# A change to a kernel

A Trainium2 kernel in Tile. Each change is traced through the code before it is run; then its result is given, and at the end why.

## The inputs

From the reference program:

~~~python
D_MODEL = 1024
BATCH = 1
SEQ = 512
DEPTH = 2
N_A = DEPTH // 2
N_B = DEPTH - N_A
CONV_WIDTH = 31
N_HEADS = 8
HEAD_DIM = 64
V_DIM = 2 * HEAD_DIM
QK_WIDTH = 2 * N_HEADS * HEAD_DIM
V_WIDTH = N_HEADS * V_DIM
N_BUCKETS = 32
MAX_DISTANCE = 128
Q_BLOCK = 128
N_EXPERTS = 16
N_GROUPS = 4
EXPERTS_PER_GROUP = N_EXPERTS // N_GROUPS
TOP_K = 2
D_EXPERT = 512
ALPHA = (2.0 * DEPTH) ** 0.25
BETA = (8.0 * DEPTH) ** -0.25
LN_EPS = 1e-5
kernel_name = "yoco_conformer_diffattn_grouped_moe"
_drawn_inputs = setup_inputs
def setup_inputs(seed: int = 0) -> dict:
    key = jax.random.key(seed)
    ks = jax.random.split(key, 32)
    nrm = jax.random.normal
    D, f32 = D_MODEL, jnp.float32
    w_kv_k = nrm(ks[9], (D, QK_WIDTH), f32) * D ** -0.5
    w_kv_v = nrm(ks[10], (D, V_WIDTH), f32) * D ** -0.5 * BETA
    return {
        "x": nrm(ks[0], (BATCH, SEQ, D), f32),
        "a_w_pw1": nrm(ks[1], (N_A, D, 2 * D), f32) * D ** -0.5,
        "a_b_pw1": 0.02 * nrm(ks[2], (N_A, 2 * D), f32),
        "a_w_dw": nrm(ks[3], (N_A, CONV_WIDTH, D), f32) * CONV_WIDTH ** -0.5,
        "a_b_dw": 0.02 * nrm(ks[4], (N_A, D), f32),
        "a_ln_g": 1.0 + 0.02 * nrm(ks[5], (N_A, D), f32),
        "a_ln_b": 0.02 * nrm(ks[6], (N_A, D), f32),
        "a_w_pw2": nrm(ks[7], (N_A, D, D), f32) * D ** -0.5 * BETA,
        "a_b_pw2": 0.02 * nrm(ks[8], (N_A, D), f32),
        "w_kv": jnp.concatenate([w_kv_k, w_kv_v], axis=1),
        "b_w_q": nrm(ks[11], (N_B, D, QK_WIDTH), f32) * D ** -0.5,
        "b_lambda": 0.1 * nrm(ks[12], (N_B, 4, HEAD_DIM), f32),
        "b_subln_g": 1.0 + 0.02 * nrm(ks[13], (N_B, V_DIM), f32),
        "b_w_o": nrm(ks[14], (N_B, V_WIDTH, D), f32) * V_WIDTH ** -0.5 * BETA,
        "rel_bias": 0.5 * nrm(ks[15], (N_BUCKETS, N_HEADS), f32),
        "ln_mix_g": 1.0 + 0.02 * nrm(ks[16], (DEPTH, D), f32),
        "ln_mix_b": 0.02 * nrm(ks[17], (DEPTH, D), f32),
        "ln_ffn_g": 1.0 + 0.02 * nrm(ks[18], (DEPTH, D), f32),
        "ln_ffn_b": 0.02 * nrm(ks[19], (DEPTH, D), f32),
        "router_w": nrm(ks[20], (D, N_EXPERTS), f32) * D ** -0.5,
        "router_bias": 0.01 * nrm(ks[21], (N_EXPERTS,), f32),
        "moe_w_gate": nrm(ks[22], (DEPTH, N_EXPERTS, D, D_EXPERT), f32) * D ** -0.5,
        "moe_w_up": nrm(ks[23], (DEPTH, N_EXPERTS, D, D_EXPERT), f32) * D ** -0.5,
        "moe_w_down": nrm(ks[24], (DEPTH, N_EXPERTS, D_EXPERT, D), f32) * D_EXPERT ** -0.5 * BETA,
    }
def setup_inputs(seed=0):
    import zlib
    import numpy as np
    out = dict(_drawn_inputs(seed))
    spreads = {}
    factors = {'a_b_pw1': 3.638, 'b_subln_g': 4.482}
    for name, (base, spread) in spreads.items():
        noise = np.random.default_rng([zlib.crc32(name.encode()), seed]).standard_normal(out[name].shape)
        drawn = base * np.exp(spread * noise) if base else spread * noise
        out[name] = __import__('jax').numpy.asarray(drawn.astype(out[name].dtype))
    for name, factor in factors.items():
        out[name] = (out[name] * factor).astype(out[name].dtype)
    return out
~~~

## The kernel

This version passes the check below. Parts that the changes do not touch are left out, as marked.

~~~python
import itertools
import math
from contextlib import ExitStack
import numpy as np
import concourse.bass as bass
import concourse.tile as tile
from concourse import mybir
from concourse._compat import with_exitstack
F32 = mybir.dt.float32
F32R = mybir.dt.float32r
F16 = mybir.dt.float16
I32 = mybir.dt.int32
AF = mybir.ActivationFunctionType
ALU = mybir.AluOpType
ET = mybir.EngineType
AX = mybir.AxisListType
PSUM = bass.MemoryType.PSUM
DRAM = bass.MemoryType.DRAM
P = 128
D = 1024
T = 512
NT = T // P
KC = D // P
TAPS = 31
HEADS = 8
E = 16
NG = 4
F = 512
EPS = 1e-5
ALPHA = 4.0 ** 0.25
# ... lines 31 to 36 stand in the diff
XL_LOW = "VVVVVVVV"
SEGS = {0: "G31", 1: "V31", 2: "V31", 3: "G31", 4: "V31", 5: "V31", 6: "P20 V11", 7: "P16 G6 V9"}
SEG_ORDER = (0, 1, 2, 3, 4, 5, 6, 7)
CV_BANKS = (4, 5, 6)
PE_BANKS = (0, 1, 2, 3)
STAT_BANKS = (2, 3, 7)
W1_LOW = "VVVVVVVVVVVVVVVV"
HL_LOW = "V"
W2_SLOT = (2, 3, 0, 1)
W2_LOW = "VVVVGGGG"
LN_LOW = "GGGGGGGG"
PRI = dict(x=0, w1=1, diag=1, prod=2, add=3, turn=3, w2=4, bp2=5, gw=5, conv=5, tiny=1, hh=1)
LN_PARTS = ((0, 1, 2), (3, 4), (5, 6), (7,))
C_ID, C_TRI, C_IOTA, C_TID, C_TIE, C_EXP, C_T16 = 0, 128, 256, 384, 388, 404, 420
C_W = 676
L_REL = 384
def shape_constants():
    c = np.zeros((P, C_W), np.float32)
    p = np.arange(P)
    c[:, C_ID:C_ID + P] = np.eye(P)
    c[:, C_TRI:C_TRI + P] = (p[:, None] < p[None, :])
    c[:, C_IOTA:C_IOTA + P] = p[None, :] + 1
    c[:, C_TID:C_TID + NT] = p[:, None] + P * np.arange(NT)[None, :]
    q = np.arange(4)
    c[:, C_TIE:C_TIE + 16] = np.where(q[None, :] < q[:, None], -2.0 ** -126, 0.0).reshape(1, -1)
    c[:, C_EXP:C_EXP + E] = np.arange(E)[None, :]
    e = np.arange(E)
    c[:, C_T16:C_T16 + E * E] = (e[None, :] < e[:, None]).astype(np.float32).reshape(1, -1)
    rel = 255 - np.arange(L_REL)
    n = np.maximum(rel, 0)
    nf = np.maximum(n, 1).astype(np.float32)
    large = 16 + (np.log(nf / 16) / math.log(8.0) * 16).astype(np.int32)
    bucket = np.where(n < 16, n, np.minimum(large, 31))
    oh = np.zeros((33, L_REL), np.float32)
    for i in range(L_REL):
        if rel[i] >= 0:
            oh[bucket[i], i] += 1
            oh[31, i] -= 1
        else:
            oh[32, i] = -BIG
    return c, oh
class Plan:
    BETWEEN, DMA = .2, 2.0
    def __init__(self):
        self.todo, self.writer, self.readers = [], {}, {}
    def add(self, eng, cost, fn, reads=(), writes=(), prio=0):
        i = len(self.todo)
        after = set()
        for k in reads:
            after.add(self.writer.get(k))
            self.readers.setdefault(k, set()).add(i)
        for k in writes:
            after.add(self.writer.get(k))
            after |= self.readers.pop(k, set())
            self.writer[k] = i
        after -= {None, i}
        self.todo.append((eng, cost, fn, after, (prio, i)))
    def run(self):
        n = len(self.todo)
        users = [[] for _ in range(n)]
        missing = [len(t[3]) for t in self.todo]
        for i, t in enumerate(self.todo):
            for j in t[3]:
                users[j].append(i)
        begin = [0.0] * n
        free, ready = {}, [i for i in range(n) if not missing[i]]
        self.log = []
        while ready:
# ... lines 105 to 108 left out
            self.log.append((at, cost, eng, prio))
            if eng != "NONE":
                free[eng] = at + cost
            for j in users[i]:
# ... lines 113 to 116 left out
                if not missing[j]:
                    ready.append(j)
# ... lines 119 to 121 left out
        self.buf, self.at = buf, 0
    def tile(self, shape):
        n = math.prod(shape[1:])
        v = self.buf[0:shape[0], self.at:self.at + n]
        self.at += n
        return v.rearrange("p (a b) -> p a b", b=shape[2]) if len(shape) == 3 else v
@with_exitstack
def trunk(ctx: ExitStack, tc, x, a_w_pw1, a_b_pw1, a_w_dw, a_b_dw, a_ln_g, a_ln_b, a_w_pw2, a_b_pw2,
# ... lines 130 to 135 left out
    def nm(s):
        uid[0] += 1
        return f"{s}_{uid[0]}"
    cp = ctx.enter_context(tc.tile_pool(name="cp", bufs=1))
    ring = ctx.enter_context(tc.tile_pool(name="ring", bufs=4))
# ... lines 141 to 148 left out
    dr = ctx.enter_context(tc.tile_pool(name="dr", bufs=1, space=DRAM))
# ... lines 150 to 156 left out
    psum_plan(all=8)
    nxt = {}
    home = (ring, "raw", RAW)
    ways = [[home]]
    def load(src, shape):
        way = ways[-1]
        way.append(way.pop(0))
        pool, tag, n = way[-1]
        raw = pool.tile(shape, F32, tag=tag, name=nm("raw"), bufs=n)
# ... lines 166 to 171 left out
    def parts(raw, low=None):
# ... lines 173 to 179 left out
    def piece(src, shape):
        return parts(load(src, shape))
# ... lines 182 to 187 left out
    def mm3(acc, sh, sl, mh, ml, first, last):
        PE.matmul(acc, sh, mh, start=first, stop=False)
        PE.matmul(acc, sh, ml, start=False, stop=False)
        return PE.matmul(acc, sl, mh, start=False, stop=last).ins
    xs = [dr.tile([T, D], F32, name=f"xs{i}") for i in range(2)]
    x1 = dr.tile([T, D], F32, name="x1")
    ys = [dr.tile([T, D], F32, name=f"ys{i}") for i in range(2)]
# ... lines 195 to 215 left out
    def rstd_of(dst, var, n, scale=None, eps=EPS):
        t = cp.tile([P, 8], F32, tag="rs_t", name=nm("rs_t"), bufs=4)
        if scale is None:
# ... lines 219 to 247 left out
    def store_rows(l, tsl, r):
        S.dma_start(xs[l][tsl], r)
        S.dma_start(ys[l][tsl], r)
# ... lines 251 to 275 left out
        V.tensor_tensor(sel, aff, rb[:, None, :].to_broadcast([P, NT, E]), op=ALU.add)
        def ranks(name, key, n):
            full = [P, n, 4, 4]
            before = scratch[:, 0:n]
            V.tensor_tensor(before, key[:, :, None, :].to_broadcast(full), key[:, :, :, None].to_broadcast(full),
                            op=ALU.subtract)
            V.tensor_tensor(before, before, tie4[:, None].to_broadcast(full), op=ALU.is_gt)
            rank = t4(name, [P, n, 4])
            V.tensor_reduce(rank, before, axis=AX.X, op=ALU.add)
            return rank
        s4 = sel.rearrange("p t (g e) -> p (t g) e", g=NG)
        rank = ranks("rank", s4, NT * NG)
        o1 = t4("o1", [P, NT, E])
        V.scalar_tensor_tensor(o1.rearrange("p t (g e) -> p (t g) e", g=NG), rank, 2.0, s4, op0=ALU.is_lt, op1=ALU.mult)
        m1 = t4("gm1", [P, NT, 1])
        gs = t4("gs", [P, NT, NG])
        V.tensor_reduce(gs, o1.rearrange("p t (g e) -> p t g e", g=NG), axis=AX.X, op=ALU.add)
        gr = ranks("grank", gs, NT)
        V.tensor_scalar(gr, gr, 0.0, None, op0=ALU.is_equal)
        msk = t4("msk", [P, NT, E], F16)
        V.scalar_tensor_tensor(msk.rearrange("p t (g e) -> p (t g) e", g=NG), rank, 2.0,
                               gr.rearrange("p t g -> p (t g)")[:, :, None].to_broadcast([P, NT * NG, 4]),
                               op0=ALU.is_lt, op1=ALU.mult)
        pc = bank([P, NT + 1, E])
        PE.matmul(pc[:, 0:NT], tri16, msk, start=True, stop=False)
        for b in range(NT - 1):
            PE.matmul(pc[:, b + 1:NT], ones16, msk[:, b:b + 1].to_broadcast([P, NT - 1 - b, E]),
                      start=False, stop=(b == NT - 2))
        pos = t4("pos", [P, NT, E])
        V.scalar_tensor_tensor(pos, pc[:, 0:NT], 1.0, msk, op0=ALU.add, op1=ALU.mult)
        for b in range(NT):
            PE.matmul(pc[:, NT], ones16, msk[:, b], start=(b == 0), stop=(b == NT - 1))
        return dict(pos=pos, msk=msk, aff=aff, pc=pc, m1=m1, gt=o1)
    def route_gates(R):
        g, m1 = R["gt"], R["m1"]
        V.tensor_tensor(g, R["aff"], R["msk"], op=ALU.mult)
        V.tensor_reduce(m1, g, axis=AX.X, op=ALU.add)
        V.reciprocal(m1, m1)
        V.tensor_scalar(m1, m1, 1.0 / ALPHA, None, op0=ALU.mult)
        V.tensor_tensor(g, g, m1.to_broadcast([P, NT, E]), op=ALU.mult)
        gp = t4("gp", [P, NT, E, 3], F16)
        V.tensor_copy(gp[:, :, :, 0], g)
        for k in (1, 2):
            V.tensor_tensor(g, g, gp[:, :, :, k - 1], op=ALU.subtract)
            V.tensor_scalar(g, g, 4096.0, None, op0=ALU.mult)
            V.tensor_copy(gp[:, :, :, k], g)
        R["gp"] = gp
        cnt = t4("cnt", [P, E])
        V.tensor_copy(cnt, R["pc"][:, NT])
        nb = t4("nb", [P, E])
        nb2 = t4("nb2", [P, E])
        V.tensor_scalar(nb, cnt, float(P), None, op0=ALU.is_gt)
        for k in (2, 3):
            V.tensor_scalar(nb2, cnt, float(k * P), None, op0=ALU.is_gt)
            V.tensor_tensor(nb, nb, nb2, op=ALU.add)
        nx = t4("nx", [P, 1])
        V.tensor_reduce(nx, nb, axis=AX.X, op=ALU.add)
        nxi = t4("nxi", [P, 1], I32)
        V.tensor_copy(nxi, nx)
# ... lines 335 to 341 stand in the diff
            st.callback(ways.pop)
            xg_bufs = []
            def onehot(pcol):
                oh = mp.tile([P, NT, P], F16, tag="oh", name=nm("oh"), bufs=3)
                V.tensor_tensor(oh, iota1[:, None, :].to_broadcast([P, NT, P]),
                                pcol.to_broadcast([P, NT, P]), op=ALU.is_equal)
                return oh
            def slot_rows(ips, n):
                pad = mp.tile([P, 4], F32, tag="pad", name=nm("pad"))
                V.tensor_scalar(pad[:, :n], ips, 0.0, 4096.0, op0=ALU.is_equal, op1=ALU.mult)
                ix = mp.tile([P, 4], I32, tag="ix", name=nm("ix"), bufs=8)
                ins = V.scalar_tensor_tensor(ix[:, :n], ips, -1.0, pad[:, :n], op0=ALU.add, op1=ALU.add)
                nxt.setdefault("rows", ins.ins)
                return ix
            def slot_gates(gps, n):
                sg = mp.tile([P, 4], F32, tag="sgate", name=nm("sgate"), bufs=8)
                t = mp.tile([P, 4], F32, tag="sgt", name=nm("sgt"))
                V.tensor_scalar(t[:, :n], gps[:, :, 2], 2.0 ** -24, None, op0=ALU.mult)
                V.scalar_tensor_tensor(t[:, :n], gps[:, :, 1], 2.0 ** -12, t[:, :n], op0=ALU.mult, op1=ALU.add)
                V.tensor_tensor(sg[:, :n], t[:, :n], gps[:, :, 0], op=ALU.add)
                return sg
            def gather(ixcol, i):
                if i < 3:
                    xg_bufs.append(mp.tile([P, D], F32, name=f"xg{i}_{l}", tag=f"xg{i}", bufs=1))
                    G.memset(xg_bufs[i], 0.0)
                xg = xg_bufs[i % 3]
                G.indirect_dma_start(out=xg, out_offset=None, in_=xsrc[:, :],
                                     in_offset=bass.IndirectOffsetOnAxis(ap=ixcol, axis=0),
                                     bounds_check=T - 1, oob_is_err=False)
                return xg
            def transposed(xg):
                xh = mp.tile([P, KC, P], F32R, tag="xgh", name=nm("xgh"))
                xl = mp.tile([P, KC, P], F32R, tag="xgl", name=nm("xgl"))
                transpose_tokens(lambda h, pt: split(xh[:, 4 * h:4 * h + 4], xl[:, 4 * h:4 * h + 4], pt), xg, True)
                return xh, xl
            def halves_in(w, get=piece):
                if isinstance(w, list):
                    return [parts(r) for r in w]
                v = w.rearrange("(p j) f -> p j f", j=KC)
                return [get(v[:, 4 * h:4 * h + 4], [P, 4, F]) for h in range(2)]
            def halves_out(w):
                if isinstance(w, list):
                    return [parts(r.rearrange("p a b -> p (a b)").rearrange("p (j d) -> p j d", j=2)) for r in w]
                v = w.rearrange("(p j) d -> p j d", j=4)
                return [piece(v[:, 2 * h:2 * h + 2], [P, 2, D]) for h in range(2)]
            def project(xh, xl, w):
                acc = bank([P, F])
                for h in range(2):
                    wh, wl = w[h]
                    for j in range(4):
                        k = 4 * h + j
                        mm3(acc, xh[:, k], xl[:, k], wh[:, j], wl[:, j], k == 0, k == KC - 1)
                return acc
            def expert(wg, wu, wd, xT, ixcol, gcol):
                xh, xl = xT
                g = project(xh, xl, halves_in(wg))
                sg = mp.tile([P, F], F32, tag="sg", name=nm("sg"))
                A.activation(sg, g, AF.Silu)
                u = project(xh, xl, halves_in(wu))
                hh = mp.tile([P, F], F32, tag="hh", name=nm("hh"))
                V.tensor_tensor(hh, sg, u, op=ALU.mult)
                hT = mp.tile([P, 4, P], F32R, tag="hTh", name=nm("hTh"))
                hL = mp.tile([P, 4, P], F32R, tag="hTl", name=nm("hTl"))
                hv = hh.rearrange("t (p j) -> t j p", j=4)
                pt = tbank([P, 4, P])
                for j in range(4):
                    PE.transpose(pt[:, j], hv[:, j], ident)
                split(hT, hL, pt)
                wdp = halves_out(wd)
                y = mp.tile([P, D], F32, tag="y", name=nm("y"))
                accs = [bank([P, 512]) for _ in range(2)]
                for h in range(2):
                    wh, wl = wdp[h]
                    for n in range(2):
                        c = slice(n * 512, (n + 1) * 512)
                        for j in range(2):
                            k = 2 * h + j
                            mm3(accs[n], hT[:, k], hL[:, k], wh[:, j, c], wl[:, j, c], k == 0, k == 3)
                for n in range(2):
                    A.activation(y[:, n * 512:(n + 1) * 512], accs[n], AF.Copy, scale=gcol)
                G.indirect_dma_start(out=ydst[:, :], out_offset=bass.IndirectOffsetOnAxis(ap=ixcol, axis=0),
# ... lines 423 to 425 left out
            def find_rows(es, ohs):
                ips = tbank([P, len(es)])
                for k, e in enumerate(es):
                    ohs[e] = onehot(R["pos"][:, :, e:e + 1])
                    for b in range(NT):
                        PE.matmul(ips[:, k:k + 1], ohs[e][:, b], tidp[:, b:b + 1], start=(b == 0), stop=(b == NT - 1))
                t = slot_rows(ips, len(es))
                for k, e in enumerate(es):
                    rows[e] = t[:, k:k + 1]
            def find_gates(es, ohs):
                gps = tbank([P, len(es), 3])
                for k, e in enumerate(es):
                    for b in range(NT):
                        PE.matmul(gps[:, k], ohs[e][:, b], R["gp"][:, b, e], start=(b == 0), stop=(b == NT - 1))
                t = slot_gates(gps, len(es))
                for k, e in enumerate(es):
                    gate[e] = t[:, k:k + 1]
            xT, ohs = {}, {}
            nxt.pop("rows", None)
            find_rows([0], ohs)
            xT[0] = transposed(gather(rows[0], 0))
            find_rows([1], ohs)
            ahd = gather(rows[1], 1)
            route_gates(R)
            n_ovf = nc.values_load(R["nxi"][0:1, 0:1], min_val=0,
                                   max_val=MAX_EXTRA)
            find_gates([0, 1], ohs)
            def extra_block(j):
                def t(name, shape, dt=F32):
                    return mp.tile(shape, dt, tag=name, name=nm(name), bufs=1)
                nb = R["nb"]
                pre3 = t("pre3", [P, E, E])
                V.tensor_tensor(pre3, cs[:, C_T16 - P:C_T16 - P + E * E].rearrange("p (a b) -> p a b", a=E),
                                nb[:, None, :].to_broadcast([P, E, E]), op=ALU.mult)
                pre = t("pre", [P, E])
                V.tensor_reduce(pre, pre3, axis=AX.X, op=ALU.add)
                pin = t("pin", [P, E])
                V.tensor_tensor(pin, pre, nb, op=ALU.add)
                s1 = t("ovs1", [P, E])
                V.tensor_scalar(s1, pre, float(j), None, op0=ALU.is_le)
                hot = t("ovhot", [P, E])
                V.scalar_tensor_tensor(hot, pin, float(j), s1, op0=ALU.is_gt, op1=ALU.mult)
                ev = t("ovev", [P, 1])
                V.tensor_tensor(s1, hot, eidx, op=ALU.mult)
                V.tensor_reduce(ev, s1, axis=AX.X, op=ALU.add)
                ei = t("ovei", [P, 1], I32)
                V.tensor_copy(ei, ev)
                er = nc.values_load(ei[0:1, 0:1], engines=(ET.SP,), min_val=0, max_val=E - 1)
                V.tensor_scalar(s1, pre, -float(P), float(P * (j + 1)), op0=ALU.mult, op1=ALU.add)
                V.tensor_tensor(s1, s1, hot, op=ALU.mult)
                off = t("ovoff", [P, 1])
                V.tensor_reduce(off, s1, axis=AX.X, op=ALU.add)
                hot_b = hot[:, None, :].to_broadcast([P, NT, E])
                w3 = t("ovw3", [P, NT, E])
                pj = t("ovpj", [P, NT, 1])
                V.tensor_tensor(w3, R["pos"], hot_b, op=ALU.mult)
                V.tensor_reduce(pj, w3, axis=AX.X, op=ALU.add)
                V.tensor_scalar(pj, pj, off[:, 0:1], None, op0=ALU.subtract)
                gj = t("ovgj", [P, NT, 3], F16)
                gj32 = t("ovgj32", [P, NT, 3])
                for k in range(3):
                    V.tensor_tensor(w3, R["gp"][:, :, :, k], hot_b, op=ALU.mult)
                    V.tensor_reduce(gj32[:, :, k:k + 1], w3, axis=AX.X, op=ALU.add)
                V.tensor_copy(gj, gj32)
                oh = onehot(pj)
                ips = tbank([P, 1])
                gps = tbank([P, 1, 3])
                for b in range(NT):
                    PE.matmul(ips, oh[:, b], tidp[:, b:b + 1], start=(b == 0), stop=(b == NT - 1))
                for b in range(NT):
# ... lines 496 to 502 stand in the diff
            def run_extra(j, blk):
                with tc.If(n_ovf > j):
                    if blk is None:
                        blk = extra_block(j)
                        blk["w"] = weights_of(blk["er"])
                    expert(*blk["w"], transposed(blk["xg"]), blk["ix"][:, 0:1], blk["sg"][:, 0:1])
                    if j + 1 < MAX_EXTRA:
                        run_extra(j + 1, None)
            def weights(e):
                w = [moe_w_gate[l, e], moe_w_up[l, e], moe_w_down[l, e]]
                return [[pre.pop(0), pre.pop(0)] if pre else v for v in w]
            groups = {0: [2, 3], 1: [4, 5, 6, 7], 5: [8, 9, 10, 11], 9: [12, 13, 14, 15]}
            first = None
            for e in range(E):
                if e in groups:
                    find_rows(groups[e], ohs)
                    find_gates(groups[e], ohs)
                cur = ahd
                if e + 2 < E:
                    ahd = gather(rows[e + 2], e + 2)
                with ExitStack() as order:
                    if e == 0:
                        order.enter_context(tc.issue_after(nxt["rows"]))
                        order.enter_context(tc.issue_after(nxt["aff"]))
# ... lines 527 to 545 stand in the diff
        layer_norm(r, g_bc, b_bc, EPS / ALPHA ** 2)
        return r
    def out_norm(l, st):
        p = st.enter_context(tc.tile_pool(name=f"on{l}", bufs=1, reuse_waits="tile"))
        return vec_bc(p, ln_ffn_g[l], f"gf{l}"), vec_bc(p, ln_ffn_b[l], f"bf{l}")
    def split_tasks(plan, hi, lo, src, n, hk, lk, sk, low="V", prio=0, lprio=None):
        plan.add("ACT", n / 1120 + .03, lambda: A.activation(hi, src, AF.Copy), sk, [hk], prio)
        name, eng, cost = dict(V=("DVE", V, n / 930 + .05), G=("POOL", G, n / 435 + .1))[low]
        plan.add(name, cost,
            lambda: eng.tensor_tensor(lo, src, hi.bitcast(F32), op=ALU.subtract), sk + [hk], [lk],
            prio if lprio is None else lprio)
    def rows_out(plan, l, b, z, zk, acc, turned, logit, rx, norm, wait=()):
        add = plan.add
        zs = [slice(512 * n, 512 * (n + 1)) for n in range(2)]
        for n in range(2):
            add("DVE", .6, lambda n=n: V.scalar_tensor_tensor(
                z[:, zs[n]], z[:, zs[n]], ALPHA, acc[n][0], op0=ALU.mult, op1=ALU.add), [acc[n][1], *wait], [(zk, n)])
        for n in range(2):
            pt, pk = turned[n]
            def turn(n=n, pt=pt):
                for j in range(4):
                    PE.transpose(pt[:, j], z[:, P * (4 * n + j):P * (4 * n + j + 1)], ident)
            add("PE", .85, turn, [(zk, n)], [pk], 1)
            add("ACT", .5, lambda n=n, pt=pt: A.activation(norm[rx][:, 4 * n:4 * n + 4], pt, AF.Copy), [pk, "late"],
                [(rx, n)])
        pl, lk = logit
        def logits():
            for j in range(KC):
                PE.matmul(pl, norm[rx][:, j], rterms[l][0][:, j], start=(j == 0), stop=(j == KC - 1))
        add("PE", .9, logits, [(rx, 0), (rx, 1)], [lk], 1)
        nk = ("norm", b)
        def stats():
            st = cp.tile([P, 2, 6], F32, tag="ln_st", name=nm("ln_st"), bufs=4)
            for n in range(2):
                V.bn_stats(st[:, n], z[:, zs[n]])
            norm["mv", b] = cp.tile([P, 2], F32, tag="ln_mv", name=nm("ln_mv"), bufs=4)
            V.bn_aggr(norm["mv", b], st)
            norm["rs", b] = cp.tile([P, 1], F32, tag="ln_rs", name=nm("ln_rs"), bufs=4)
            V.tensor_scalar(norm["rs", b], norm["mv", b][:, 1:2], EPS, None, op0=ALU.add)
        add("DVE", 1.5, stats, [(zk, 0), (zk, 1)], [nk])
        add("POOL", .5, lambda: G.tensor_tensor(norm["rs", b], norm["rs", b], mhalf[:, 0:1], op=ALU.pow), [], [nk])
        add("DVE", .3, lambda: negated_logits(l, lg[:, b], pl, norm["mv", b], norm["rs", b]), [nk, lk], [("lg", b)])
        for n in range(2):
            def affine(n=n):
                V.scalar_tensor_tensor(z[:, zs[n]], z[:, zs[n]], norm["mv", b][:, 0:1], norm["g"][:, zs[n]],
                                       op0=ALU.subtract, op1=ALU.mult)
                V.scalar_tensor_tensor(z[:, zs[n]], z[:, zs[n]], norm["rs", b][:, 0:1], norm["b"][:, zs[n]],
                                       op0=ALU.mult, op1=ALU.add)
            add("DVE", 1.4, affine, [nk, "ln_g", "ln_b"], [(zk, n)], 1)
        add("SP", 2.9, lambda: store_rows(l, slice(P * b, P * (b + 1)), z[:, 0:D]), [(zk, 0), (zk, 1)], [], 2)
    sb0, sb1, sm0, sm1 = ExitStack(), ExitStack(), ExitStack(), ExitStack()
    m0_stack, ma_stack, mb_stack = ExitStack(), ExitStack(), ExitStack()
    more0 = [(sm0.enter_context(raw_pool("right")), "b", 2)]
    m0 = m0_stack.enter_context(tc.tile_pool(name="m0", bufs=1, reuse_waits="tile"))
    xt = [m0.tile([P, D], F32, name=f"xt{b}") for b in range(NT)]
    xh = m0.tile([P, KC, T], F32R, name="xh0")
    xl = m0.tile([P, KC, T], F32R, name="xl0")
    ma = ma_stack.enter_context(tc.tile_pool(name="m0a", bufs=1, reuse_waits="tile"))
    h = ma.tile([P, KC, T + TAPS - 1], F32, name="hglu")
# ... lines 605 to 611 left out
    yb = [more0[0][0].tile([P, 4, T], F32, tag="b", name=nm("yconv"), bufs=2) for _ in range(2)]
    y = [yb[c // 4][:, c % 4] for c in range(KC)]
    raws = [ring.tile([P, 2048], F32, tag="raw", name=nm("raw"), bufs=RAW) for _ in range(4)]
# ... lines 615 to 736 left out
    for q in range(4):
        for cc in range(2):
            c = 2 * q + cc
            two = []
            for g in range(2):
# ... lines 742 to 748 left out
                two.append(n)
# ... lines 750 to 798 left out
    def conv(c, segs):
# ... lines 800 to 802 left out
        at, w = None, 0
        for si, seg in enumerate(segs):
# ... lines 805 to 841 left out
            elif eng == "V":
                to = at[1] if at and at[0] == "bk" else next(cv_bank)
                for v in range(w, w + n):
                    dst = y[c] if v == w + n - 1 else bk[to]
                    dk = ("y", c) if v == w + n - 1 else ("bk", to)
                    if at is None:
# ... lines 848 to 856 left out
            else:
                for v in range(w, w + n):
                    if at is None:
# ... lines 860 to 908 left out
    def change():
        ma_stack.close()
        mb = mb_stack.enter_context(tc.tile_pool(name="m0b", bufs=1, reuse_waits="tile"))
        more0.insert(0, (sm0.enter_context(raw_pool("right")), "a", 2))
# ... lines 913 to 930 left out
    add("ACT", .4, lambda: A.activation(late["bb"], bk[7][0:HEADS, 0:L_REL], AF.Copy), [("bk", 7)], ["bb"], 3)
    add("SP", .5, lambda: S.dma_start(brel, late["bb"][:, None, :].to_broadcast([HEADS, P, L_REL])), ["bb"], [], 3)
    def pw2(b, n, ks):
        tsl = slice(P * b, P * (b + 1))
        for k in ks:
            s = W2_SLOT[2 * (k // 4) + n]
            wh, wl = v4(his[s]), v4(los[s])
            mm3(bk[2 * (b % 2) + n], xh[:, k, tsl], xl[:, k, tsl], wh[:, k % 4], wl[:, k % 4], k == 0, k == KC - 1)
    def w2_keys(k, n):
        s = W2_SLOT[2 * (k // 4) + n]
        return [(t, s, u) for t in ("hi", "lo") for u in [(k % 4) // 2]]
    add("NONE", 0, lambda: None, [], [("A", i) for i in range(4)] + a_keys + [(t, c) for t in ("sh", "sl") for c in range(KC)])
    for c in range(KC):
        add("DVE", .6, lambda c=c: V.tensor_tensor(y[c], y[c], bk[PM], op=ALU.subtract), [("bk", PM)], [("y", c)])
        add("DVE", .6, lambda c=c: V.tensor_tensor(y[c], y[c], bk[PR], op=ALU.mult), [("bk", PR)], [("y", c)])
        add("ACT", .5, lambda c=c: A.activation(y[c], y[c], AF.Silu, scale=vt[:, 24 + c:25 + c],
                                                bias=vt[:, 32 + c:33 + c]), ["table"], [("y", c)])
        split_tasks(plan, xh[:, c], xl[:, c], y[c], 512, ("sh", c), ("sl", c), [("y", c)], LN_LOW[c])
        for b in range(2):
            for n in range(2):
                add("PE", .645, lambda b=b, n=n, c=c: pw2(b, n, [c]), [("sh", c), ("sl", c)] + w2_keys(c, n),
                    [("bk", 2 * b + n)], 2)
    add("ACT", 1.3, lambda: load_sigmoid(vt[:, 0:1]), [], ["table"], 1)
    for b in rx:
        for n in range(2):
            if b >= 2:
                for k in range(0, KC, 2):
                    add("PE", 1.29, lambda b=b, n=n, k=k: pw2(b, n, [k, k + 1]),
                        [(t, j) for t in ("sh", "sl") for j in (k, k + 1)] + w2_keys(k, n),
                        [("bk", 2 * (b % 2) + n)], 2)
        rows_out(plan, 0, b, xt[b], ("xt", b), [(bk[n], ("bk", n)) for n in (2 * (b % 2), 2 * (b % 2) + 1)],
                 [(v4(bk[n]), ("bk", n)) for n in (6, 7)], (bk[4 + b % 2][:, 0:E], ("bk", 4 + b % 2)),
                 ("rx", b % 2), late)
    first0 = []
    def first_load(i):
        pool, tag, n = home if i < 4 else more0[(i - 4) // 2]
        raw = pool.tile([P, 4, F], F32, tag=tag, name=nm("raw"), bufs=n)
        w = (moe_w_gate, moe_w_up, moe_w_down)[i // 2 % 3][0, i // 6]
        if i // 2 % 3 < 2:
            S.dma_start(raw, w.rearrange("(p j) f -> p j f", j=KC)[:, 4 * (i % 2):4 * (i % 2) + 4])
        else:
            S.dma_start(raw.rearrange("p a b -> p (a b)").rearrange("p (j d) -> p j d", j=2),
                        w.rearrange("(p j) d -> p j d", j=4)[:, 2 * (i % 2):2 * (i % 2) + 2])
        first0.append(raw)
    for i in range(8):
        keys = [("raw", i)] if i < 4 else ["late"] if i < 6 else [("y", c) for c in range(4 * (i - 6), 4 * (i - 6) + 4)]
        add("SP", 2.91, lambda i=i: first_load(i), ["late"] if i >= 4 else [], keys + ["order"], 0)
    with tc.manual_schedule(engines={ET.PE, ET.DVE, ET.Activation, ET.Pool, ET.SP}):
        plan.run()
    psum_plan(mm=6, tp=2)
    R = route(lg, rank_room(late["rx", 0]))
    mb_stack.close()
    m0_stack.close()
    def qk_pieces(w, j, get=piece):
        v = w.rearrange("(k p) (m c) -> m p k c", p=P, m=2)
        return get([v[m][:, :, P * j:P * (j + 1)] for m in range(2)], [P, 2, KC, P])
    qk_w = dict(kT=w_kv[:, 0:D], qT=b_w_q[0])
    def ahead0():
        nxt["wv"] = dense_pieces(w_kv, D, load)
# ... lines 990 to 996 stand in the diff
    more1 = [(spv, "b", 2), (spk, "a", 2)]
    vv = [spv.tile([P, NT, 512], F32, tag="b", name=nm("vv"), bufs=2) for _ in range(2)]
    kq = [spk.tile([P, 2, 2, T], F32, tag="a", name=nm("kq"), bufs=2) for _ in range(2)]
    obs, xst, cst_, ats = ExitStack(), ExitStack(), ExitStack(), ExitStack()
    obp = obs.enter_context(tc.tile_pool(name="m1v", bufs=1, side="right", reuse_waits="tile"))
    ob = [obp.tile([P, HEADS, P], F32, name=f"ob{i}") for i in rx]
    xp = xst.enter_context(tc.tile_pool(name="m1x", bufs=1, side="right", reuse_waits="tile"))
    xh = xp.tile([P, KC, T], F32R, name="xh1")
    xl = xp.tile([P, KC, T], F32R, name="xl1")
    cb = cst_.enter_context(tc.tile_pool(name="cmb0", bufs=1, reuse_waits="tile"))
    xa = [cb.tile([P, KC, P], F32, name=nm("xa")) for _ in range(2)]
    raws = [*nxt["wv"], nxt["kT"], nxt["qT"]]
    his = [ring.tile([P, 2048], F32R, tag="hi", name=nm("hi")) for _ in range(4)]
    los = [ring.tile([P, 2048], F32R, tag="lo", name=nm("lo")) for _ in range(4)]
    psum_plan(all=8)
    bk = [pbank("all", [P, 512]) for _ in range(8)]
    lg = cp.tile([P, NT, E], F32, tag="lg", name=nm("lg"))
    late = {}
    plan = Plan()
    add = plan.add
    TP, PO, MM = 4, 5, (6, 7)
    def flat(t):
        n = len(t.shape)
        return t if n == 2 else t.rearrange({3: "p a b -> p (a b)", 4: "p a b c -> p (a b c)"}[n])
    def out_piece(w, c0, hf):
        return lambda raw: S.dma_start(v4(raw), w[:, c0:c0 + 512].rearrange("(h j p) c -> h p j c", h=2, p=P)[hf])
    def qk_piece(name, j):
        def get(raw):
            dst = raw.rearrange("p (m k c) -> p m k c", m=2, k=KC)
            v = qk_w[name].rearrange("(k p) (m c) -> m p k c", p=P, m=2)
            for m in range(2):
                S.dma_start(dst[:, m], v[m][:, :, P * j:P * (j + 1)])
        return get
    pieces = [("V", 0, 0), ("V", 0, 1), ("K", 0), ("Q", 0), ("K", 1), ("Q", 1), ("V", 1, 0), ("V", 1, 1),
              ("K", 2), ("Q", 2), ("K", 3), ("Q", 3), ("O", 0, 0), ("O", 0, 1), ("O", 1, 0), ("O", 1, 1)]
    slot = {p: i % 4 for i, p in enumerate(pieces)}
    def weight_load(p):
        s = slot[p]
        get = {"V": lambda: out_piece(w_kv, D + 512 * p[1], p[2]), "O": lambda: out_piece(b_w_o[0], 512 * p[1], p[2]),
               "K": lambda: qk_piece("kT", p[1]), "Q": lambda: qk_piece("qT", p[1])}[p[0]]()
        add("SP", 2.91, lambda: get(flat(raws[s])), [], [("raw", s)])
    def weight_parts(p, low):
        s = slot[p]
        for u in range(2):
            v = slice(1024 * u, 1024 * (u + 1))
            split_tasks(plan, his[s][:, v], los[s][:, v], flat(raws[s])[:, v], 1024, ("hi", s, u), ("lo", s, u),
                        [("raw", s)], low[u], 3)
    def w_keys(p, u):
        return [(t, slot[p], u) for t in ("hi", "lo")]
    for i, p in enumerate(pieces[:4]):
        weight_parts(p, W_LOW[2 * i:2 * i + 2])
    for b in rx:
        r = ob[b].rearrange("p a b -> p (a b)")
        okeys = [("ob", b, j) for j in range(4)]
        add("SP", 1.46, lambda b=b, r=r: S.dma_start(r, ys[0][P * b:P * (b + 1)]), [], okeys)
    for b in rx:
        r = ob[b].rearrange("p a b -> p (a b)")
        okeys = [("ob", b, j) for j in range(4)]
# ... lines 1055 to 1096 left out
        at = ats.enter_context(tc.tile_pool(name="m1a", bufs=1, reuse_waits="tile"))
# ... lines 1098 to 1247 left out
            t2_at[0] += 1
            pt = v4(bk[tb])[:, 0:nh]
            def turn(h0=h0, nh=nh, pt=pt):
                for k in range(nh):
                    PE.transpose(pt[:, k], ob[i][:, h0 + k], ident)
            add("PE", .213 * nh, turn, [("o", i, h0 + k) for k in range(nh)], [("bk", tb)], 1)
            add("ACT", .1 + .1 * nh, lambda hs=hs, pt=pt: A.activation(late["oh"][q][:, hs], pt, AF.Copy,
                                                                      scale=sub[:, 0:1]),
                [("bk", tb), "late"], [("oh", q, h0)], 1)
            add("DVE", .06 + .15 * nh, lambda hs=hs, pt=pt: V.scalar_tensor_tensor(
                late["ol"][q][:, hs], pt, sub[:, 0:1], late["oh"][q][:, hs].bitcast(F32), op0=ALU.mult,
                op1=ALU.subtract), [("bk", tb), ("oh", q, h0)], [("ol", q, h0)], 1)
    def zt(i):
        return late["z"] if i == NT - 1 else ob[i + 1].rearrange("p a b -> p (a b)")
    def project_out(i):
        q = i % 2
        add("SP", 1.46, lambda: S.dma_start(zt(i), x1[P * i:P * (i + 1)]), [("x1", i), "late"],
            [("o", i + 1, h) for h in range(HEADS) if i < NT - 1] + [(("z", i), 0), (("z", i), 1)], 0)
        for n in range(2):
            for k in range(KC):
                p = ("O", n, k // 4)
                g = 0 if k < 4 else 4 if k < 6 else 6
                add("PE", .645, lambda n=n, k=k, s=slot[p]: mm3(
                    bk[MM[n]], late["oh"][q][:, k], late["ol"][q][:, k], v4(his[s])[:, k % 4], v4(los[s])[:, k % 4],
                    k == 0, k == KC - 1), [("oh", q, g), ("ol", q, g)] + w_keys(p, (k % 4) // 2), [("bk", MM[n])], 2)
    def close_rows(i):
        rows_out(plan, 1, i, Later(lambda: zt(i)), ("z", i), [(bk[m], ("bk", m)) for m in MM],
                 [(v4(bk[t]), ("bk", t)) for t in T2], (bk[PO][:, 256:256 + E], "pl"), "rx", late)
    turned_out(3)
    for i in (2, 1, 0):
        attend(3, [i])
        project_out(i + 1)
        turned_out(i)
        close_rows(i + 1)
    project_out(0)
    close_rows(0)
    add("ACT", 1.3, lambda: load_sigmoid(nlam[:, 0:1]), [("sm", k, m) for k in range(4) for m in range(2)], [], 0)
    first1 = []
    def first_load(i):
        pool, tag, n = order1[i]
        raw = pool.tile([P, 4, F], F32, tag=tag, name=nm("raw"), bufs=n)
        w = (moe_w_gate, moe_w_up, moe_w_down)[i // 2 % 3][1, i // 6]
        if i // 2 % 3 < 2:
            S.dma_start(raw, w.rearrange("(p j) f -> p j f", j=KC)[:, 4 * (i % 2):4 * (i % 2) + 4])
        else:
            S.dma_start(raw.rearrange("p a b -> p (a b)").rearrange("p (j d) -> p j d", j=2),
                        w.rearrange("(p j) d -> p j d", j=4)[:, 2 * (i % 2):2 * (i % 2) + 2])
        first1.append(raw)
    order1 = [more1[0], more1[1], home, home, home, home, more1[1], more1[0]]
    where = [[("vv", 0, b) for b in rx], [("kq", 0, a, m) for a in range(2) for m in range(2)]] \
        + [[("raw", s)] for s in range(4)] + [[("kq", 1, a, m) for a in range(2) for m in range(2)],
                                              [("vv", 1, b) for b in rx]]
    for i in range(8):
        add("SP", 2.91, lambda i=i: first_load(i), [], where[i] + ["order"], 1)
    with tc.manual_schedule(engines={ET.PE, ET.DVE, ET.Activation, ET.Pool, ET.SP}):
        plan.run()
    ats.close()
    psum_plan(mm=6, tp=2)
    R = route(lg, rank_room(late["rx"]))
# ... lines 1307 to 1313 stand in the diff
            S.dma_start(out[0, P * b:P * (b + 1)], r)
    sb1.close()
    sm1.close()
    pst.close()
_INS = ["x", "a_w_pw1", "a_b_pw1", "a_w_dw", "a_b_dw", "a_ln_g", "a_ln_b", "a_w_pw2", "a_b_pw2",
        "w_kv", "b_w_q", "b_lambda", "b_subln_g", "b_w_o", "rel_bias",
        "ln_mix_g", "ln_mix_b", "ln_ffn_g", "ln_ffn_b",
        "router_w", "router_bias", "moe_w_gate", "moe_w_up", "moe_w_down"]
def kernel(**inputs):
    import concourse.bacc as bacc
    from concourse.bass_utils import run_bass_kernel_spmd
    nc = bacc.Bacc("TRN2", target_bir_lowering=False, num_devices=1)
    arrays, args = {}, []
    cst, relhot = shape_constants()
    for name in _INS + ["cst", "relhot"]:
        a = np.ascontiguousarray({"cst": cst, "relhot": relhot}[name] if name in ("cst", "relhot") else inputs[name])
        arrays[f"in_{name}"] = a
        args.append(nc.dram_tensor(f"in_{name}", a.shape, mybir.dt.from_np(a.dtype), kind="ExternalInput").ap())
    args.append(nc.dram_tensor("out", (1, T, D), F32, kind="ExternalOutput").ap())
    with tile.TileContext(nc) as tc:
        trunk(tc, *args)
    r = run_bass_kernel_spmd(nc, [arrays], core_ids=[0])
    return r.results[0]["out"]
~~~

## The check

Each version is built for the chip and then run in the instruction-level simulator with its race detector on. The run must end, and the outputs must be finite and agree with the reference within bounds. A version can fail by a data race, a semaphore race, a deadlock, NaN or inf, wrong values, a read of memory that it has not written, or a refusal by the build. The simulator fills memory that was never written with NaN and refuses most reads of bytes that still belong to an earlier tile. Tile gives a tile its slot at its first write; tiles of one tag take their slots in the order in which the code first writes them, while other ready work may be reordered; a deadlock over slots is found when the kernel is built.

## Change 1, to the kernel above

~~~diff
--- before.py
+++ after.py
@@ -31,6 +31,7 @@
 LAM0 = 0.8 - 0.6 * math.exp(-0.3 * 1)
 BIG = 1.0e30
 MAX_EXTRA = 7
+EXTRA_AT = 7
 RAW = 4
 SPLITS = 2
 W_LOW = "VV" * 16
@@ -335,7 +336,7 @@
         R["nb"], R["nxi"] = nb, nxi
     def raw_pool(side=None):
         return tc.tile_pool(name=nm("raw"), bufs=1, reuse_waits="tile", **({"side": side} if side else {}))
-    def moe(l, R, xsrc, ydst, more, order, pre, ahead):
+    def moe(l, R, xsrc, ydst, order, spare, pre, ahead):
         with ExitStack() as st:
             mp = st.enter_context(tc.tile_pool(name=f"moe{l}", bufs=2, reuse_waits="tile"))
             ways.append(list(order))
@@ -496,7 +497,7 @@
                     PE.matmul(gps[:, 0], oh[:, b], gj[:, b], start=(b == 0), stop=(b == NT - 1))
                 ix = slot_rows(ips, 1)
                 sg = slot_gates(gps, 1)
-                xg = gather(ix[:, 0:1], E + j)
+                xg = gather(ix[:, 0:1], EXTRA_AT + 3)
                 return dict(er=er, ix=ix, sg=sg, xg=xg)
             def weights_of(er):
                 return [w[l, bass.ds(er, 1)].rearrange("o a b -> (o a) b") for w in (moe_w_gate, moe_w_up, moe_w_down)]
@@ -527,19 +528,14 @@
                     expert(*weights(e), xT[e], rows[e], gate[e])
                 if e + 1 < E:
                     xT[e + 1] = transposed(cur)
-                if e == E - 2:
+                if e == EXTRA_AT - 1:
                     first = extra_block(0)
-            ways.append([home])
+                if e == EXTRA_AT:
+                    ways.append([spare])
+                    first["w"] = weights_of(first["er"])
+                    run_extra(0, first)
+                    ways.pop()
             ahead()
-            first["w"] = weights_of(first["er"])
-            n = 1 if ahead is ahead0 else 2
-            if n == 1:
-                ways[-1] = more[:1]
-            for i in range(n):
-                first["w"][i] = halves_in(first["w"][i], load)
-            ways[-1] = more[2 - n:]
-            run_extra(0, first)
-            ways.pop()
     def combine(pool, ysrc, tb, g_bc, b_bc):
         r = pool.tile([P, D], F32, tag="cr", name=nm("cr"), bufs=4)
         nxt["load"] = S.dma_start(r, ysrc[P * tb:P * (tb + 1)])
@@ -990,7 +986,7 @@
         for name in ("kT", "qT"):
             nxt[name] = qk_pieces(qk_w[name], 0, load)
     gf, bf = out_norm(0, sb0)
-    moe(0, R, xs[0], ys[0], more0, [home] * RAW + [more0[0]] * 2 + [more0[1]] * 2, first0, ahead0)
+    moe(0, R, xs[0], ys[0], [home] * RAW + [more0[0]] * 2 + [more0[1]] * 2, more0[0], first0, ahead0)
     sm0.close()
     spv, spk = raw_pool("right"), raw_pool("right")
     spv, spk = (sm1.enter_context(p) for p in (spv, spk))
@@ -1307,7 +1303,7 @@
     xst.close()
     obs.close()
     gf, bf = out_norm(1, sb1)
-    moe(1, R, xs[1], ys[1], more1, order1, first1, lambda: None)
+    moe(1, R, xs[1], ys[1], order1, more1[1], first1, lambda: None)
     with tc.tile_pool(name="cmb1", bufs=1, reuse_waits="tile") as cb:
         for b in range(NT):
             r = combine(cb, ys[1], b, gf, bf)
~~~

### Trace

1. The diff, hunk by hunk.
 - A constant `EXTRA_AT = 7`.
 - `moe` takes `order, spare` in place of `more, order`.
 - `extra_block` gathers with index `EXTRA_AT + 3` = 10 instead of `E + j`. This picks one of the three `xg` buffers.
 - In the expert loop, `extra_block(0)` moves from e=14 to e=6. `run_extra(0, first)` moves from after the loop to the end of e=7, with its weights in `spare`. The `[home]` way for `ahead()` and the early weight loads go.
 - Layer 0 call: spare is `more0[0]`. Layer 1 call: spare is `more1[1]`.

2. Arguments. The new order is `l, R, xsrc, ydst, order, spare, pre, ahead`. Layer 0 passes a list of 8 ways, `more0[0]`, `first0`, `ahead0`; layer 1 passes `order1, more1[1], first1, lambda`. Both match. `with ExitStack() as order` rebinds the name `order`, but `ways.append(list(order))` ran before the loop. Closed.

3. Which tuple is `more0[0]`? `change()` does `more0.insert(0, (..., "a", 2))`, and it runs in the plan before the call. So spare is tag "a" with 2 slots in layer 0, and `more1[1]` = `(spk, "a", 2)` in layer 1. Both pools stay open through the call: `sm0.close()` and `sm1.close()` follow `moe`.

4. The `xg` buffers. Does the gather for the extra block overwrite rows still wanted?
 - e=6: `cur` is gather 7 (buffer 1) and `ahd` is gather 8 (buffer 2). After expert 6, `xT[7] = transposed(cur)` reads buffer 1. Then `extra_block(0)` gathers into 10 % 3 = 1. Buffer 1 has just been read.
 - e=7: `cur` is gather 8 (buffer 2); gather 9 goes to buffer 0. Expert 7 runs, `xT[8]` reads buffer 2, and `run_extra` reads buffer 1.
 - Nested blocks j=1..6 gather into buffer 1 again, each after the previous `transposed(blk["xg"])`. Gather 9 in buffer 0 is untouched. With `E + j` at this place, j=2 would have taken 18 % 3 = 0 and overwritten it; the fixed index avoids that.
 - e=8: gather 10 takes buffer 1 after the block's reads. The tracked write-after-read orders it.
 The branch `i < 3` is not taken for 10, and the memsets of gathers 0, 1 and 2 precede e=6. Rows skipped by the bounds check therefore hold finite old data. Closed.

5. Are the inputs of `extra_block` ready at e=6? It reads `R["nb"]`, `R["pos"]`, `R["gp"]`, `eidx` and the C_T16 part of `cs`. `route_gates(R)` ran before the loop, and `pos` and `gp` are still read at e=9 by the last group. `n_ovf` is also loaded before the loop. If no block overflows, `hot` is zero, `ev` is 0 and `er` is 0. `pj` is then 0, which matches no `iota1` value (1..128), and all indices become 4095 and are skipped.

6. Weights inside the branch. `first["w"]` now holds three access patterns, not lists. `halves_in` and `halves_out` take the non-list path, as `run_extra` already does for `blk is None` with the same `weights_of`. The shapes [P,4,512] and [P,2,1024] are both 2048 floats, one raw slot. `er` was loaded for `ET.SP`. The loads were already issued on that queue (the body of `load` is left out, but this path was used by the nested blocks).

7. Can the 2 slots of tag "a" block? Six loads per block alternate over 2 slots, and `piece` splits each raw tile directly after its load. Tiles of tag "a" before the branch belong to experts up to 7. Expert 7 takes loads 34..39 of the 8-way cycle, positions 2..7; layer 0 there has home, home, a, a, b, b. All are split by code before the branch. Expert 8 starts at position 0, and its "a" tiles are written later in code order. In layer 1 the "a" positions are 1 and 6, with the same argument. No cycle. `ways.pop()` after the branch restores the same rotating list, its position unchanged.

8. `ahead0` lost its `[home]` way. Where do its loads land? The loop makes 16 × 6 = 96 requests, less 8 from `first0`, so 88 loads; 88 mod 8 = 0. The next four ways are `home` four times. `raws = [*nxt["wv"], nxt["kT"], nxt["qT"]]` must fill the four slots indexed by `i % 4`, so four loads, all in `ring`. Were one in `more0`, `sm0.close()` would pull its pool away; the count shows none is.

9. Tiles alive across the branch. `xT[8]` is written before it and read by expert 8 after it. Tags `xgh` and `xgl` have 2 slots. xT[7] holds A and xT[8] holds B; the first extra block takes A once expert 7 has read it. The second nested block needs a slot while B is still held. Is that a cycle? It would be if slots rotated strictly. Slots, however, come from a free pool at first write, and A is released by the last matmul of the extra block that reads it. So each nested block reuses A, and expert 8 then reads B. Two slots suffice with one tile held.

10. `ix` and `sgate`, 8 slots each. By code order: [0], [1], [2,3], [4-7], [8-11], extra 0, extras 1..6, then [12-15], 13 in all. During the branch only [8-11] is held, and at most two extra tiles live beside it. The thirteenth finds a free slot from the pool. The tiles of experts 0..7 have had their last scatter issued in code before the branch. Closed on the same allocation rule.

11. `oh` (3 slots) and the two `tp` banks. Group 5 is finished with its one-hots in `find_gates` at e=5. The extra block takes one `oh` and both banks (`ips`, `gps`), released by `slot_rows` and `slot_gates`. Nothing of either tag is held over the branch, since `transposed(cur)` empties its banks into `xh`, `xl` before. The `mm` banks of expert 7 are read by its activations and its VectorE multiply before it. Hence no PSUM bank waits on code after the branch.

12. The scatter to `ydst`. The lines that end the scatter call are left out. Its destination is a `dr` tile, whose accesses Tile orders with those of experts 7 and 8. Token sets for one expert's first 128 slots and its extra block are disjoint through `pos` minus `off`. Reordering the additions between experts changes only rounding. All extras are still added before `combine` or, in layer 0, the second plan reads `ys`.

13. Space. No new tag or shape appears in `mp`; `spare` uses existing slots.

14. Weighing. No certain fault was found. The riskiest new access is the second nested block's `transposed` while `xT[8]` is held; allocation from the free pool closes it. Next is the `xg` overwrite, closed by `gather(ix[:, 0:1], EXTRA_AT + 3)`. The remaining risk is a slot deadlock if release inside the nested branches were stricter. The forecast is a pass.

Verdict before the run: it passes the check (chance of passing: 79 in 100).

### Result

The version deadlocked.

~~~text
DeadlockException: Deadlock detected!
Tile raw_775_5029 (needed by I-5030, InstDMACopy from kernel.py::171) is waiting for a slot of tag 'raw' of pool 'ring' (bufs=4); all of that tag's slots are held by raw_725_4773, raw_728_4781, raw_733_4816, raw_736_4824.
Tile raw_807_5191 (needed by I-5192, InstDMACopy from kernel.py::171) is waiting for a slot of tag 'b' of pool 'raw_2' (bufs=2); all of that tag's slots are held by raw_767_4986, raw_770_4994.
Tile xgh_387_3249 (needed by I-3248, BassTileConditionalBlock from kernel.py::505) is waiting for a slot of tag 'xgh' of pool 'moe0' (bufs=2); only 1 of that tag's slots is held (by xgh_383_3232), but this control-flow block can't start until as many are free as its body uses.
If the tiles on a line above must be live at the same time, raise bufs= for their tag or give some of them another tag.
  line 1329, in kernel: with tile.TileContext(nc) as tc:
~~~

## Trying a fix

The third line of the message is the root: the conditional block I-3248 wants both slots of tag `xgh` free in pool `moe0`, and `xgh_383_3232` holds one. That tile is `xT[8]`. `xT[e + 1] = transposed(cur)` writes it at e=7 before `run_extra(0, first)`, and expert 8 reads it only afterwards. The nested body makes seven `xgh` tiles over two slots, so the block reserves both before it starts; step 9 let it start with one. The `raw` lines for `ring` and `raw_2` likely show prefetched weights queued behind the block. The change set this off by moving `run_extra` between that transpose and expert 8. A repair must leave no `xgh` or `xgl` tile live across the branch. Moving the transpose behind it does so without another slot for either tag.

~~~diff
--- before.py
+++ after.py
@@ -527,8 +527,4 @@
                         order.enter_context(tc.issue_after(nxt["aff"]))
                     expert(*weights(e), xT[e], rows[e], gate[e])
-                if e + 1 < E:
-                    xT[e + 1] = transposed(cur)
-                if e == EXTRA_AT - 1:
-                    first = extra_block(0)
                 if e == EXTRA_AT:
                     ways.append([spare])
@@ -536,4 +532,8 @@
                     run_extra(0, first)
                     ways.pop()
+                if e + 1 < E:
+                    xT[e + 1] = transposed(cur)
+                if e == EXTRA_AT - 1:
+                    first = extra_block(0)
             ahead()
     def combine(pool, ysrc, tb, g_bc, b_bc):
~~~

Expert 7 has read `xT[7]` before the branch, so both slots of `xgh` and `xgl` can be free. Gather 8 stays in buffer 2 and gather 9 in buffer 0, while extra blocks use buffer 1. The tightest count is `ix` and `sgate`: two tiles held, of experts 8 to 11 and extra 0, plus six in the body, fills exactly eight slots. Other reserved tags hold nothing in code order. A hidden second reservation is the main risk; a pass is likely. Chance of passing: 81 in 100.

The patched version passed the check.

The pass bears out the reported conflict: with no `xgh` or `xgl` tile held over the branch, the block can be placed; the patched version was not run on a chip. The patch cures the fault for the check and keeps the block at e=7. It gives up transposing expert 8's tokens ahead of the block. The pass also shows that `ix` and `sgate` fit; no other printed place needs mending. The try's "A repair must leave no `xgh` or `xgl` tile live across the branch" was too strict. By the message's count, eight slots for each of the two tags would also hold the seven of the body and the one held, if the memory allows it; a third slot alone would not, since the body would then use all three. Its "Other reserved tags hold nothing in code order" rests in part on left-out lines, such as those of `parts`; the pass agrees with it.

## Why change 1 failed

The rule is the message's own: a conditional block "can't start until as many are free as its body uses". Expert 8, which would free the held slot, comes after the block in code. Its `project` needs a bank of a tag that the block's own projections write first, so it likely waited for the block. Before change 1 the block followed the whole loop, where `if e + 1 < E` left no such tile.

On a chip. The build stops while the instructions are being ordered, so no program exists and nothing reaches a chip.

The trace in hindsight. Step 9 went wrong. It saw `xT[8]` held across the branch and asked the right question, then closed it with "Slots, however, come from a free pool at first write" and "Two slots suffice with one tile held". That treats the nested body's tiles as separate requests, while a `tc.If` block is scheduled as one unit. Counting seven `transposed` calls in the body, capped at the two slots of `mp`, against one free slot would have exposed the conflict.

Step 14 repeats the assumption when it calls allocation from the free pool the closing reason.

Step 10 uses the same assumption for `ix` and `sgate`. Under the block rule, the body asks for six of eight while group [8-11] and `first` hold two, so it just fits once group [4-7] is released. The patched version passed with these tags unchanged. Step 10's count of 13 holds for `ix` only: `find_gates([0, 1], ohs)` writes one tile for both experts, so `sgate` has 12.

Step 7 looked only at tag `a`, so its "No cycle" covers that tag alone. Its load positions recount correctly, as does step 8's 88 mod 8 = 0.

To carry over. When a `tc.If` block is placed or moved, count for each pool tag the tiles its whole nested body uses, capped at `bufs`, against the slots left free by tiles written before the block and read only after it. A tile prefetched across the block, such as the next expert's transposed tokens, is the first to check.
